# A change to a kernel

A Trainium2 kernel in Tile. Each change is traced through the code before it is run; then its result is given, and at the end why.

## The inputs

From the reference program:

~~~python
D_MODEL = 1024
BATCH = 1
SEQ = 512
DEPTH = 1
CHUNK = 64
ROPE_THETA = 10000.0
RMS_EPS = 1e-6
NEG_INF = -1e30
A_HEADS = 8
A_HEAD_DIM = 64
A_WIDTH = A_HEADS * A_HEAD_DIM
IDX_HEADS = 8
IDX_DIM = 64
IDX_ROPE_DIM = 32
TOPK_MAX = 256
SPARSE_Q_BLOCK = 32
B_HEADS = 8
B_NOPE_DIM = 64
B_ROPE_DIM = 32
B_QK_DIM = B_NOPE_DIM + B_ROPE_DIM
B_V_DIM = 64
B_WIDTH = B_HEADS * B_V_DIM
Q_LORA = 384
KV_LORA = 256
DENSE_Q_BLOCK = 128
D_MIX = A_WIDTH + B_WIDTH
IN_SPLITS = (A_WIDTH, A_WIDTH, A_WIDTH, A_WIDTH, IDX_HEADS * IDX_DIM, IDX_DIM, IDX_HEADS,
             Q_LORA, KV_LORA, B_ROPE_DIM, B_WIDTH)
D_IN = 4 * A_WIDTH + IDX_HEADS * IDX_DIM + IDX_DIM + IDX_HEADS + Q_LORA + KV_LORA + B_ROPE_DIM + B_WIDTH
kernel_name = "hybrid_dsa_mla_parallel_heads"
_drawn_inputs = setup_inputs
def setup_inputs(seed: int = 0) -> dict:
    key = jax.random.key(seed)
    ks = jax.random.split(key, 12)
    f32 = jnp.float32
    def gain(k, n):
        return 1.0 + 0.02 * jax.random.normal(k, (DEPTH, n), f32)
    x = jax.random.normal(ks[0], (BATCH, SEQ, D_MODEL), f32)
    norm_gain = gain(ks[1], D_MODEL)
    w_in = jax.random.normal(ks[2], (DEPTH, D_MODEL, D_IN), f32) * D_MODEL ** -0.5
    a_q_norm = gain(ks[3], A_HEAD_DIM)
    a_k_norm = gain(ks[4], A_HEAD_DIM)
    b_q_latent_norm = gain(ks[5], Q_LORA)
    b_kv_latent_norm = gain(ks[6], KV_LORA)
    w_uq = jax.random.normal(ks[7], (DEPTH, Q_LORA, B_HEADS * B_QK_DIM), f32) * Q_LORA ** -0.5
    w_ukv = jax.random.normal(ks[8], (DEPTH, KV_LORA, B_HEADS * (B_NOPE_DIM + B_V_DIM)), f32) * KV_LORA ** -0.5
    b_q_norm = gain(ks[9], B_QK_DIM)
    b_k_norm = gain(ks[10], B_QK_DIM)
    w_out = jax.random.normal(ks[11], (DEPTH, D_MIX, D_MODEL), f32) * D_MIX ** -0.5
    return {"x": x, "norm_gain": norm_gain, "w_in": w_in, "a_q_norm": a_q_norm,
            "a_k_norm": a_k_norm, "b_q_latent_norm": b_q_latent_norm,
            "b_kv_latent_norm": b_kv_latent_norm, "w_uq": w_uq, "w_ukv": w_ukv,
            "b_q_norm": b_q_norm, "b_k_norm": b_k_norm, "w_out": w_out}
def setup_inputs(seed=0):
    import zlib
    import numpy as np
    out = dict(_drawn_inputs(seed))
    spreads = {}
    factors = {'norm_gain': 6.317,
     'a_q_norm': 8.0,
     'a_k_norm': 8.0,
     'b_q_latent_norm': 8.0,
     'b_kv_latent_norm': 8.0,
     'b_q_norm': 8.0,
     'b_k_norm': 8.0}
    for name, (base, spread) in spreads.items():
        noise = np.random.default_rng([zlib.crc32(name.encode()), seed]).standard_normal(out[name].shape)
        drawn = base * np.exp(spread * noise) if base else spread * noise
        out[name] = __import__('jax').numpy.asarray(drawn.astype(out[name].dtype))
    for name, factor in factors.items():
        out[name] = (out[name] * factor).astype(out[name].dtype)
    return out
~~~

## The kernel

This version passes the check below.

~~~python
from contextlib import ExitStack
import numpy as np
import concourse.bass as bass
import concourse.tile as tile
from concourse import mybir
from concourse._compat import with_exitstack
F32 = mybir.dt.float32
F32R = mybir.dt.float32r
AF = mybir.ActivationFunctionType
OP = mybir.AluOpType
AX = mybir.AxisListType
S = 512
D = 1024
NT = S // 128
EPS = 1e-6
NEG = -1e30
TOPK = 128
COL = {"q_a": 0, "k_a": 512, "v_a": 1024, "g_a": 1536, "q_i": 2048, "k_i": 2560,
       "c_q": 2632, "c_kv": 3016, "k_rope": 3272, "g_b": 3304}
def constants():
    pos = np.arange(S, dtype=np.float32)
    def table(d):
        half = d // 2
        freqs = np.power(10000.0, -np.arange(half) * 2.0 / d).astype(np.float32)
        ang = (pos[:, None] * freqs[None, :]).astype(np.float64)
        c, s = np.cos(ang), np.sin(ang)
        t = np.stack([np.concatenate([c, c], 1), np.concatenate([-s, s], 1)], 1)
        return t.reshape(NT, 128, 2, d).transpose(1, 2, 0, 3).reshape(128, -1).astype(np.float32)
    q = np.arange(128)
    mask = np.where((q[None, :] // 64) <= (q[:, None] // 64), 0.0, NEG).astype(np.float32)
    wide = np.concatenate([np.zeros((128, 384), np.float32), mask], 1)
    return np.ascontiguousarray(
        np.concatenate([table(64), table(32), np.eye(128, dtype=np.float32), wide], 1))
AHEAD = 8
BANKS = {"mm": 3, "tr": 2, "sc": 2, "pv": 1}
LAG_KI = 7500
LAG_SMALL = 2500
LAG_QI = 3000
LAG_SCALE = 3000
LAG_QA = 12000
LAG_KA = 10500
KEEP_QI = 5
KEEP_GATE = 9
KEEP_QK = 9
KEEP_LATENT = 9
TK = (5, 2, 8, 9, 14, 4)
I0, I1, I2 = 9, 5, 20
B1, B2, B3, B4 = 84, 23, 11, 7
A0, A1, OA = 2, 62, 18
W_A = (3, 2, 2)
STEPS_B = [("q", 0, 3), ("t", 1, 2), ("q", 0, 2), ("v", -2, 0), ("p", -1, 0), ("q", 0, 1), ("v", -2, 1),
           ("t", 1, 1), ("q", 0, 0), ("p", -1, 1), ("t", 1, 0), ("p", -1, 2)]
STEPS_A = [("q", 0, 3), ("q", 0, 2), ("v", -2, 0), ("v", -2, 1), ("q", 0, 1), ("p", -1, 1), ("p", -1, 0),
           ("q", 0, 0), ("p", -1, 2)]
DRAIN_B = [("p", 0, 2), ("v", -1, 0), ("p", 0, 0), ("v", -1, 1), ("p", 0, 1), ("v", 0, 0), ("v", 0, 1)]
DRAIN_A = [("v", -1, 0), ("p", 0, 0), ("v", -1, 1), ("p", 0, 1), ("v", 0, 0), ("p", 0, 2), ("v", 0, 1)]
TURN_BANK = ("pv", "tr", "tr")
PT_BANK_B = ("tr", "mm", "tr")
PT_BANK_A = ("mm", "tr", "tr")
Z_POOL_B, Z_POOL_A = (1, 3), (3, 0)
@with_exitstack
def layer(ctx: ExitStack, tc: tile.TileContext, x, norm_gain, w_in, a_q_norm, a_k_norm, b_q_latent,
          b_kv_latent, w_uq, w_ukv, b_q_norm, b_k_norm, w_out, cst, out):
    nc = tc.nc
    P = ctx.enter_context(tc.tile_pool(name="sb", bufs=1))
    PS = ctx.enter_context(tc.tile_pool(name="ps", bufs=1, space=bass.MemoryType.PSUM))
    ctx.enter_context(tc.manual_schedule(engines={mybir.EngineType.PE}))
    E = lambda e: nc.gpsimd if e == "P" else nc.vector
    BUFS = {"tmp": 5, "sml": 12, "b8": 4, "qk8": 4, "V": 2, "gm": 11, "bk": 2, "bq": 2, "pt2": 4, "pt1": 4, "wst": 3, "wh": 9,
            "wl": 9, "z0": 2, "z1": 2, "z2": 2, "z3": 2, "m8": 4}
    def sb(tag, shape, dt=F32, name=None):
        return P.tile(list(shape), dt, name=name or tag, tag=tag, bufs=BUFS[tag])
    def tmp(shape=(128, 512)):
        return sb("tmp", shape)
    def small(n):
        return sb("sml", (128, n))
    def psum(tag):
        return PS.tile([128, 512], F32, name=tag, tag=tag, bufs=BANKS[tag])
    def f32(ap):
        return ap.bitcast(F32)
    def rows(ap, n):
        return bass.AP(tensor=ap.tensor, offset=ap.offset, ap=[[0, 128], [1, n]])
    def tok(t):
        return slice(t * 128, t * 128 + 128)
    clock = [0.0]
    waiting = []
    def matmul(o, l, r, start, stop):
        nc.tensor.matmul(o, l, r, start=start, stop=stop)
        clock[0] += max(r.shape[-1], 128) * 0.417
    def transpose(o, i, idn):
        nc.tensor.transpose(o, i, idn)
        clock[0] += 107.0
    def later(ns, fn):
        waiting.append((clock[0] + ns, len(waiting), fn))
    def tick():
        while True:
            due = [w for w in waiting if w[0] <= clock[0]]
            if not due:
                return
            w = min(due, key=lambda e: e[:2])
            waiting.remove(w)
            w[2]()
    def settle():
        while waiting:
            w = min(waiting, key=lambda e: e[:2])
            waiting.remove(w)
            w[2]()
    def run(g):
        for _ in g:
            tick()
    def take(g, n):
        for _ in range(n):
            if next(g, None) is None:
                return
            yield 1
    def weave(*streams):
        live = [[g, n, 0] for g, n in streams]
        while live:
            s = min(live, key=lambda e: e[2] / e[1])
            if next(s[0], None) is None:
                live.remove(s)
            s[2] += 1
            tick()
    def low(g, offset):
        while True:
            with tc.high_priority(offset=-offset):
                if next(g, None) is None:
                    return
            yield 1
    def mm3(o, lh, ll, rh, rl, first, last):
        matmul(o, lh, rh, first, False)
        matmul(o, lh, rl, False, False)
        matmul(o, ll, rh, False, last)
    def mm2(o, l, rh, rl, first, last):
        matmul(o, l, rh, first, False)
        matmul(o, l, rl, False, last)
    xv = x.rearrange("(t p) d -> p t d", p=128)
    xin = [sb("qk8", (128, 2, D), name=f"xin{i}") for i in range(2)]
    ident = P.tile([128, 128], F32, name="ident")
    grow = tmp((16, 128))
    wst = sb("qk8", (128, 8, 104), name="smw")
    wv = w_in.rearrange("(k p) c -> p k c", p=128)
    SWH, SWL = sb("V", (128, 8, 104), F32R, "swh"), sb("V", (128, 8, 104), F32R, "swl")
    for t in range(NT):
        nc.sync.dma_start(xin[t // 2][:, t % 2], xv[:, t])
        if t == NT - 1:
            for a in range(0, 8, 4):
                ks = slice(a, a + 4)
                nc.sync.dma_start(wst[:, ks, 0:32], wv[:, ks, 3272:3304])
                nc.sync.dma_start(wst[:, ks, 32:104], wv[:, ks, 2560:2632])
                nc.scalar.copy(SWH[:, ks], wst[:, ks])
                nc.gpsimd.tensor_tensor(SWL[:, ks], wst[:, ks], f32(SWH[:, ks]), op=OP.subtract)
        if t == 1:
            nc.sync.dma_start(ident, cst[:, 768:896])
            nc.sync.dma_start(grow[0:8], norm_gain.rearrange("(k p) -> k p", p=128))
            nc.sync.dma_start(grow[8:11], b_q_latent.rearrange("(k p) -> k p", p=128))
            nc.sync.dma_start(grow[11:13], b_kv_latent.rearrange("(k p) -> k p", p=128))
    nhalf = P.tile([128, 8], F32, name="nhalf")
    nc.gpsimd.memset(nhalf, -0.5)
    ones = P.tile([128, 1], F32, name="ones")
    nc.gpsimd.memset(ones, 1.0)
    def rsqrt(dst, src):
        nc.gpsimd.tensor_tensor(dst, src, nhalf[:, :src.shape[-1]], op=OP.pow)
    copies, subs, used = [], [], [0]
    def first(ins, m):
        for c in copies[used[0] + 1 + m:]:
            tc.add_manual_dep(c.ins, ins.ins.name, mybir.DependencyInfo(
                mybir.DependencyClass.NoSync, mybir.DependencyReason.DATA), reason="order")
    plan, where, done = [], {}, []
    IN = {"q_a": 0, "k_a": 512, "v_a": 1024, "g_a": 1536, "q_i": 2048, "g_b": 3304}
    def weight(name, eng="P", high="A"):
        part = None
        if "/" in name:
            name, part = name.split("/")
        if name in IN:
            w, k0, k1, c, n = w_in, 0, 8, IN[name], 512
        elif name == "c_q":
            w, k0, k1, c, n = w_in, 0, 8, 2632, 384
        elif name == "c_kv":
            w, k0, k1, c, n = w_in, 0, 8, 3016, 256
        elif name[:3] == "ukv":
            w, k0, k1, c, n = w_ukv, 0, 2, 512 * int(name[3]), 512
        elif name[:2] == "uq":
            w, k0, k1, c, n = w_uq, 0, 3, 384 * int(name[2]), 384
        else:
            k0, k1 = {"ob": (4, 8), "oa": (0, 3), "oz": (3, 4)}[name[:2]]
            w, c, n = w_out, 512 * int(name[2]), 512
        ks = list(range(k0, k1))
        if part:
            a, b = part.split(":")
            ks = ks[int(a):int(b)]
        for i, k in enumerate(ks):
            where[name, k - k0] = len(plan)
            plan.append((w, k, c, n, eng[i % len(eng)], high[i % len(high)]))
    def chunk(w, k, c, n, eng, he):
        st = sb("wst", (128, n))
        nc.sync.dma_start(st, w[k * 128:(k + 1) * 128, c:c + n])
        h = sb("wh", (128, n), F32R)
        l = sb("wl", (128, n), F32R)
        if he == "A":
            copies.append(nc.scalar.copy(h, st))
        else:
            E(he).tensor_copy(h, st)
        i = E(eng).tensor_tensor(l, st, f32(h), op=OP.subtract)
        if eng == "P":
            subs.append(i)
        return h, l
    def wt(name, i):
        j = where[name, i]
        used[0] = max(used[0], j)
        while len(done) < min(len(plan), j + AHEAD):
            done.append(chunk(*plan[len(done)]))
        return done[j]
    weight("q_i", "PPPD")
    weight("c_kv", "P")
    weight("c_q", "D")
    for n in ("g_b/0:2", "ukv0", "g_b/2:3", "uq0", "g_b/3:5", "ukv1", "g_b/5:6", "uq1", "g_b/6:8"):
        weight(n, "P")
    for n in ("g_a", "q_a", "k_a", "v_a", "ob0", "ob1", "oa0", "oa1", "oz0", "oz1"):
        weight(n, *{'oa1': ('PPPD', 'AD'), 'oz1': ('PPPD',), 'oa0': ('PPD',)}.get(n, "P"))
    def tok_jobs(name, nk, lh, ll, n, tiles, use, c=0):
        def job(t):
            def step(a, k):
                h, l = wt(name, k)
                mm3(a[:, :n], lh(k)[:, tok(t)], ll(k)[:, tok(t)], h[:, c:c + n], l[:, c:c + n], k == 0, k == nk - 1)
            return nk, step, lambda a: use(t, a)
        return [job(t) for t in tiles]
    def feat_jobs(name, nk, rh, rl, tiles, use):
        def job(c, m):
            def step(a, k):
                h, l = name(k) if callable(name) else wt(name, k)
                mm3(a[:m], h[:, c:c + m], l[:, c:c + m], rh(k), rl(k), k == 0, k == nk - 1)
            return nk, step, lambda a: use((c, m), a)
        return [job(c, m) for c, m in tiles]
    def stream(jobs, group=2, banks=("mm",), skew=True):
        order, start = [], 0
        for i, (nk, _, _) in enumerate(jobs):
            s = start if skew else start - start % nk
            order += [(s + k, i, k) for k in range(nk)]
            start += nk / group
        acc = {}
        for _, i, k in sorted(order):
            nk, step, use = jobs[i]
            if k == 0:
                acc[i] = psum(banks[i % len(banks)])
            step(acc[i], k)
            if k == nk - 1:
                use(acc.pop(i))
            yield 1
    gains = P.tile([128, 13], F32, name="gains")
    XH = [sb("b8", (128, 4, S), F32R, f"xh{i}") for i in range(2)]
    XL = [sb("b8", (128, 4, S), F32R, f"xl{i}") for i in range(2)]
    def xh(k):
        return XH[k // 4][:, k % 4]
    def xl(k):
        return XL[k // 4][:, k % 4]
    for t in range(NT):
        xt = xin[t // 2][:, t % 2]
        r = small(4)
        sq = tmp(), tmp()
        nc.scalar.activation(sq[0], xt[:, 0:512], AF.Square, scale=D ** -0.5, accum_out=r[:, 0:1])
        nc.vector.tensor_tensor_reduce(sq[1], xt[:, 512:], xt[:, 512:], 1.0 / D, EPS, OP.mult, OP.add, r[:, 1:2])
        nc.vector.tensor_tensor(r[:, 2:3], r[:, 0:1], r[:, 1:2], op=OP.add)
        rsqrt(r[:, 3:4], r[:, 2:3])
        w = D // 2 if t == NT - 1 else D
        for a in range(0, D, w):
            xs = xt[:, a:a + w]
            nc.vector.tensor_scalar(xs, xs, r[:, 3:4], None, op0=OP.mult)
    gp = psum("pv")
    transpose(gp[:, :13], grow[:13], ident[:13, :13])
    nc.scalar.copy(gains, gp[:, :13])
    xb = {}
    def x_turn(t):
        hf = t // 2
        if t % 2 == 0:
            xb[hf] = [psum(b) for b in (("tr", "tr", "sc", "sc"), ("mm", "mm", "mm", "tr"))[hf]]
        for k in range(8):
            c = (k % 2) * 256 + (t % 2) * 128
            transpose(xb[hf][k // 2][:, c:c + 128], xin[hf][:, t % 2, k * 128:k * 128 + 128], ident)
        for k in range(8 if t % 2 else 0):
            p = xb[hf][k // 2][:, (k % 2) * 256:(k % 2) * 256 + 256]
            h, l = [f(k)[:, hf * 256:hf * 256 + 256] for f in (xh, xl)]
            nc.scalar.activation(h, p, AF.Copy, scale=gains[:, k:k + 1])
            nc.vector.scalar_tensor_tensor(l, p, gains[:, k:k + 1], f32(h), op0=OP.mult, op1=OP.subtract)
    cs32 = P.tile([128, 2, NT, 32], F32, name="cs32")
    wide = P.tile([128, 512], F32, name="wide")
    gb = P.tile([128, 2, 96], F32, name="gb")
    ga = P.tile([128, 2, 64], F32, name="ga")
    def table(dst, raw, g, d):
        h = d // 2
        nc.gpsimd.tensor_tensor(dst[:, 0], raw[:, 0], g[:, None, :].to_broadcast([128, NT, d]), op=OP.mult)
        for a, b in ((0, h), (h, 0)):
            nc.gpsimd.tensor_tensor(dst[:, 1, :, a:a + h], raw[:, 1, :, a:a + h],
                                    g[:, None, b:b + h].to_broadcast([128, NT, h]), op=OP.mult)
    TB = [P.tile([128, 2, NT, 32], F32, name=f"tb{i}") for i in range(2)]
    TA = [P.tile([128, 2, NT, 64], F32, name=f"ta{i}") for i in range(2)]
    gqk = P.tile([128, 64], F32, name="gqk")
    def tables():
        raw = tmp((128, 2, NT, 64))
        nc.sync.dma_start(raw, cst[:, 0:512])
        for i in range(2):
            table(TB[i], cs32, gb[:, i, 64:96], 32)
        nc.gpsimd.tensor_tensor(gqk, gb[:, 0, 0:64], gb[:, 1, 0:64], op=OP.mult)
        for i in range(2):
            table(TA[i], raw, ga[:, i], 64)
    def halves(ap):
        return ap.rearrange("p h (s d) -> p h s d", s=2)
    def rope_mul(m1, m2, src, tab, t, heads, d):
        h = d // 2
        nc.vector.tensor_tensor(
            halves(m2), halves(src)[:, :, ::-1, :],
            tab[:, 1, t].rearrange("p (s d) -> p s d", s=2)[:, None].to_broadcast([128, heads, 2, h]), op=OP.mult)
        nc.vector.tensor_tensor(m1, src, tab[:, 0, t][:, None, :].to_broadcast([128, heads, d]), op=OP.mult)
    def split(h, l, p):
        nc.scalar.copy(h, p)
        return nc.vector.tensor_tensor(l, p, f32(h), op=OP.subtract)
    sm = P.tile([128, NT, 104], F32, name="sm")
    KIH = sb("z3", (128, S), F32R, "kih")
    KIL = sb("z3", (128, S), F32R, "kil")
    def use_small(_, a):
        st = tmp()
        nc.scalar.copy(st[:104], a[:104])
        def turn():
            p = psum("tr")
            for t in range(NT):
                transpose(p[:, t * 104:t * 104 + 104], st[:104, tok(t)], ident[:104, :104])
            nc.scalar.copy(sm.rearrange("p t c -> p (t c)"), p[:, :416])
            kid = tmp((128, NT, 128))
            k4 = kid.rearrange("p t (u d) -> p t u d", u=2)
            m = tmp((128, 2, NT, 32))
            src = sm[:, :, 32:64]
            nc.vector.tensor_tensor(m[:, 0], src, cs32[:, 0], op=OP.mult)
            nc.vector.tensor_tensor(halves(m[:, 1]), halves(src)[:, :, ::-1, :], halves(cs32[:, 1]), op=OP.mult)
            for u in range(2):
                nc.vector.tensor_tensor(k4[:, :, u, 0:32], m[:, 0], m[:, 1], op=OP.add)
                nc.vector.tensor_copy(k4[:, :, u, 32:64], sm[:, :, 64:96])
            def turn2():
                p = psum("tr")
                for t in range(NT):
                    transpose(p[:, tok(t)], kid[:, t], ident)
                split(KIH, KIL, p)
            later(LAG_KI, turn2)
        later(LAG_SMALL, turn)
    cq, ckv, cqs, ckvs = [], [], [], []
    def latent(a, gcol, hl, sqs, tag):
        h = sb(tag, (128, S), F32R, "lath")
        l = sb(tag, (128, S), F32R, "latl")
        sq = tmp()
        g = gains[:, gcol + len(hl):gcol + len(hl) + 1]
        nc.scalar.activation(sq, a, AF.Square)
        first(nc.scalar.activation(h, a, AF.Copy, scale=g), KEEP_LATENT)
        nc.vector.scalar_tensor_tensor(l, a, g, f32(h), op0=OP.mult, op1=OP.subtract)
        if sqs:
            nc.gpsimd.tensor_tensor(sqs[0], sqs[0], sq, op=OP.add)
        else:
            sqs.append(sq)
        hl.append((h, l))
    def lat_q(_, a):
        latent(a, 8, cq, cqs, "gm")
    def lat_kv(_, a):
        latent(a, 11, ckv, ckvs, "pt2")
    for t in range(NT):
        x_turn(t)
    sm_acc = psum("pv")
    def small_step(hf, k):
        c = slice(hf * 256, hf * 256 + 256)
        mm3(sm_acc[:104, c], SWH[:, k], SWL[:, k], xh(k)[:, c], xl(k)[:, c], k == 0, k == 7)
    for k in range(8):
        small_step(0, k)
    qi_ = stream(tok_jobs("q_i", 8, xh, xl, 512, [1, 2, 3], lambda t, a: use_qi(t, a)), 3, skew=True)
    for k in range(8):
        small_step(1, k)
        run(take(qi_, 1))
        if k == 2:
            nc.sync.dma_start(cs32, cst[:, 512:768])
    nc.sync.dma_start(wide, cst[:, 896:1408])
    for i, (b, a) in enumerate(((b_q_norm, a_q_norm), (b_k_norm, a_k_norm))):
        nc.sync.dma_start(gb[:, i], rows(b, 96))
        nc.sync.dma_start(ga[:, i], rows(a, 64))
    use_small(None, sm_acc)
    HALF = slice(0, 64), slice(64, 128)
    QI = [sb("qk8", (128, 4, 384), F32R, f"qi{u}") for u in range(2)]
    def use_qi(t, a):
        q = tmp()
        q3 = q.rearrange("p (h d) -> p h d", h=8)
        m = tmp((128, 8, 32))
        first(nc.scalar.copy(q, a), KEEP_QI)
        rope_mul(q3[:, :, 0:32], m, q3[:, :, 0:32], cs32, t, 8, 32)
        nc.vector.tensor_tensor(q3[:, :, 0:32], q3[:, :, 0:32], m, op=OP.add)
        def turn():
            p = psum("tr")
            for h in range(4):
                transpose(p[:, tok(h)], q[:, tok(h)], ident)
            p3 = p.rearrange("p (h c) -> p h c", h=4)
            for u in range(2):
                a, b = QI[u][HALF[u], :, tok(t - 1)], QI[u][HALF[1 - u], :, tok(t - 1)]
                split(a, b, p3[HALF[u]])
        later(LAG_QI, turn)
    run(qi_)
    with tc.issue_after(subs[-1].ins):
        tables()
    dve = [None]
    masks = {0: wide[:, 384:512]}
    ACC = {t: P.tile([128, (t + 1) * 128], F32, name=f"acc{t}") for t in (1, 2, 3)}
    def index():
        for t in (3, 2, 1):
            n = (t + 1) * 128
            acc = masks[t] = ACC[t]
            for h in range(8):
                u = h % 2
                p = psum(("sc", "tr")[h % 2])
                matmul(p[:, :n], QI[u][:, h // 2, tok(t - 1)], KIH[:, :n], True, False)
                matmul(p[:, :n], QI[u][HALF[u], h // 2, tok(t - 1)], KIL[HALF[u], :n], False, True)
                r = tmp()
                nc.scalar.activation(r[:, :n], p[:, :n], AF.Relu)
                w = sm[:, t, 96 + h:97 + h]
                if h == 0:
                    nc.vector.tensor_scalar(acc, r[:, :n], w, None, op0=OP.mult)
                else:
                    nc.vector.scalar_tensor_tensor(acc, r[:, :n], w, acc, op0=OP.mult, op1=OP.add)
                yield 1
            dve[0] = nc.vector.scalar_tensor_tensor(acc, acc, 512 ** -0.5, wide[:, 512 - n:], op0=OP.mult, op1=OP.add).ins
    def topk():
        for _ in range(TOPK // 8):
            for t in (3, 2, 1):
                with tc.issue_after(dve[0]):
                    m = sb("m8", (128, 8))
                    nc.vector.max(m, masks[t])
                    dve[0] = nc.vector.match_replace(masks[t], m, masks[t], -3e38).ins
                yield 1
        for t in (1, 2, 3):
            nc.vector.tensor_scalar(masks[t], masks[t], -2e38, NEG, op0=OP.is_gt, op1=OP.mult)
    ix = index()
    lkv = stream(feat_jobs("c_kv", 8, xh, xl, [(0, 128), (128, 128)], lat_kv), 2, ("pv", "mm"), False)
    lq = stream(feat_jobs("c_q", 8, xh, xl, [(0, 128), (128, 128), (256, 128)], lat_q), 3, ("mm",), True)
    run(take(lkv, I0))
    weave((lkv, 16 - I0), (take(ix, I1), I1))
    weave((take(lq, I2), I2), (ix, 24 - I1))
    tk = topk()
    rl = P.tile([128, 8], F32, name="rl")
    rl2 = P.tile([128, 8], F32, name="rl2")
    kr = P.tile([128, NT, 32], F32, name="kr")
    kb = P.tile([128, NT], F32, name="kb")
    def latent_scales():
        pss = psum("mm")
        for i, s in enumerate((cqs[0], ckvs[0])):
            for t in range(NT):
                nc.tensor.matmul(pss[:, 4 * i + t:4 * i + t + 1], s[:, tok(t)], ones, start=True, stop=True)
        t8 = small(8)
        nc.vector.tensor_scalar(t8[:, 0:4], pss[:, 0:4], 1.0 / 384, EPS, op0=OP.mult, op1=OP.add)
        nc.vector.tensor_scalar(t8[:, 4:8], pss[:, 4:8], 1.0 / 256, EPS, op0=OP.mult, op1=OP.add)
        rsqrt(rl, t8)
        nc.vector.scalar_tensor_tensor(rl2, rl, 1.0 / 96, rl, op0=OP.mult, op1=OP.mult)
    weave((lq, 24 - I2), (take(tk, TK[0]), TK[0]))
    gA, gB = [], []
    def gate_jobs(name, res):
        def use(_, a):
            g = sb("gm", (128, S), name="gate")
            first(nc.scalar.activation(g, a, AF.Tanh, scale=0.5), KEEP_GATE)
            dve[0] = nc.vector.scalar_tensor_tensor(g, g, 1.0, a, op0=OP.add, op1=OP.mult).ins
            nc.gpsimd.tensor_scalar(g, g, 0.5, 0.0, op0=OP.mult, op1=OP.add)
            res.append(g)
        return feat_jobs(name, 8, xh, xl, [(i * 128, 128) for i in range(4)], use)
    gb_ = stream(gate_jobs("g_b", gB), 4, ("mm", "mm", "tr", "pv"), False)
    later(LAG_SCALE, latent_scales)
    weave((take(gb_, 8), 8), (take(tk, TK[1]), TK[1]))
    settle()
    sq = tmp((128, 2, NT, 32))
    ssr = small(4)
    src = sm[:, :, 0:32]
    nc.scalar.activation(sq[:, 0], src, AF.Square)
    nc.vector.tensor_reduce(ssr, sq[:, 0], axis=AX.X, op=OP.add)
    nc.vector.tensor_scalar(kb, ssr, 1.0 / 96, EPS, op0=OP.mult, op1=OP.add)
    nc.vector.tensor_tensor(kr, src, TB[1][:, 0], op=OP.mult)
    nc.vector.tensor_tensor(halves(sq[:, 1]), halves(src)[:, :, ::-1, :], halves(TB[1][:, 1]), op=OP.mult)
    nc.vector.tensor_tensor(kr, kr, sq[:, 1], op=OP.add)
    KST, VB, QST = {}, {}, {}
    nqb = P.tile([128, NT, 8], F32, name="nqb")
    def up_kv(hf):
        K = KST[hf] = sb("qk8", (128, NT, 4, 96), name="kst")
        V = VB[hf] = sb("V", (128, NT, 4, 128), F32R, "vb")
        def use(t, a):
            a3 = a.rearrange("p (h d) -> p h d", h=4)
            sq = tmp((128, 4, 64))
            r = small(8)
            nc.scalar.activation(sq, a3[:, :, 0:64], AF.Square)
            nc.scalar.activation(V[:, t, :, 0:64], a3[:, :, 64:128], AF.Copy, scale=rl[:, 4 + t:5 + t])
            nc.scalar.copy(K[:, t, :, 0:64], a3[:, :, 0:64])
            nc.vector.tensor_reduce(r[:, 0:4], sq, axis=AX.X, op=OP.add)
            nc.vector.tensor_scalar(r[:, 0:4], r[:, 0:4], rl2[:, 4 + t:5 + t], kb[:, t:t + 1], op0=OP.mult, op1=OP.add)
            nc.vector.scalar_tensor_tensor(V[:, t, :, 64:128], a3[:, :, 64:128], rl[:, 4 + t:5 + t],
                                           f32(V[:, t, :, 0:64]), op0=OP.mult, op1=OP.subtract)
            rsqrt(r[:, 4:8], r[:, 0:4])
            nc.gpsimd.tensor_tensor(K[:, t, :, 64:96], kr[:, t][:, None, :].to_broadcast([128, 4, 32]),
                                    r[:, 4:8][:, :, None].to_broadcast([128, 4, 32]), op=OP.mult)
            nc.vector.tensor_scalar(r[:, 0:4], r[:, 4:8], rl[:, 4 + t:5 + t], None, op0=OP.mult)
            nc.vector.tensor_tensor(K[:, t, :, 0:64], K[:, t, :, 0:64],
                                    r[:, 0:4][:, :, None].to_broadcast([128, 4, 64]), op=OP.mult)
        yield from stream(tok_jobs(f"ukv{hf}", 2, lambda k: ckv[k][0], lambda k: ckv[k][1], 512, range(NT), use), 1, ("sc",))
    def up_q(hf):
        Q = QST[hf] = sb("qk8", (128, NT, 4, 96), name="qst")
        def use(t, a):
            a3 = a[:, :384].rearrange("p (h d) -> p h d", h=4)
            sq = tmp((128, 4, 96))
            r = small(8)
            m = tmp((128, 4, 32))
            nc.scalar.activation(sq, a3, AF.Square)
            rope_mul(Q[:, t, :, 64:96], m, a3[:, :, 64:96], TB[0], t, 4, 32)
            nc.vector.tensor_tensor(Q[:, t, :, 0:64], a3[:, :, 0:64], gqk[:, None, :].to_broadcast([128, 4, 64]), op=OP.mult)
            nc.vector.tensor_reduce(r[:, 0:4], sq, axis=AX.X, op=OP.add)
            nc.vector.tensor_scalar(r[:, 0:4], r[:, 0:4], rl2[:, t:t + 1], EPS, op0=OP.mult, op1=OP.add)
            rsqrt(r[:, 4:8], r[:, 0:4])
            nc.vector.tensor_scalar(nqb[:, t, hf * 4:hf * 4 + 4], r[:, 4:8], rl[:, t:t + 1], -(96 ** -0.5),
                                    op0=OP.mult, op1=OP.mult)
            nc.gpsimd.tensor_tensor(Q[:, t, :, 64:96], Q[:, t, :, 64:96], m, op=OP.add)
        yield from stream(tok_jobs(f"uq{hf}", 3, lambda k: cq[k][0], lambda k: cq[k][1], 384, range(NT), use), 1, ("sc",))
    def up(hf):
        yield from up_kv(hf)
        yield from up_q(hf)
    weave((up(0), 20), (take(gb_, 12), 12), (take(tk, TK[2]), TK[2]))
    weave((up(1), 20), (gb_, 12), (take(tk, TK[3]), TK[3]))
    PTB = [[(0, 0), (0, 1), (0, 2), (0, 3)], [(1, 1), (1, 2), (1, 3), (3, 3)], [(2, 2), (2, 3)]]
    def attention(heads, turn, score, mask, nq, V, gate, finish):
        Z, PT, OV = {}, {}, {}
        def qk(h, t):
            n = (t + 1) * 128
            sc = psum("sc")
            score(h, t, sc[:, :n], n)
            z = Z[h, t] = sb(f"z{t}", (128, n))
            r = small(4)
            dve[0] = nc.vector.tensor_tensor_reduce(z, sc[:, :n], mask(t), nq(h, t), 3e38, OP.add, OP.min, r[:, 0:1]).ins
            nc.scalar.activation(z, z, AF.Exp, bias=r[:, 0:1], scale=-1.0, accum_out=r[:, 1:2])
            nc.vector.reciprocal(r[:, 2:3], r[:, 1:2])
            if t in (Z_POOL_B if turn else Z_POOL_A):
                nc.gpsimd.tensor_scalar(z, z, r[:, 2:3], 0.0, op0=OP.mult, op1=OP.add)
            else:
                nc.scalar.activation(z, z, AF.Copy, scale=r[:, 2:3])
        def pt(h, b):
            p = psum((PT_BANK_B if turn else PT_BANK_A)[b])
            n = len(PTB[b]) * 128
            for i, (j, t) in enumerate(PTB[b]):
                transpose(p[:, tok(i)], Z[h, t][:, tok(j)], ident)
            tag = "pt2" if n == 512 else "pt1"
            ph, pl = sb(tag, (128, n), F32R, "ph"), sb(tag, (128, n), F32R, "pl")
            split(ph, pl, p[:, :n])
            PT[h, b] = ph, pl
        def pv(h, part):
            v = [V(h, j) for j in range(NT)]
            if part == 0:
                OV[h] = psum("pv")
                mm2(OV[h], v[0], *PT[h, 0], True, False)
                return
            o = OV[h]
            h1, l1 = PT[h, 1]
            mm2(o[:, 128:], v[1], h1[:, :384], l1[:, :384], False, False)
            mm2(o[:, 256:], v[2], *PT[h, 2], False, False)
            mm2(o[:, 384:], v[3], h1[:, 384:], l1[:, 384:], False, True)
            if h % 2 == 0:
                OV["ov"] = tmp()
            ov = OV["ov"]
            d, s = (slice(0, 64), slice(64, 128)) if h % 2 == 0 else (slice(64, 128), slice(0, 64))
            nc.scalar.copy(ov[d], o[s])
            nc.vector.tensor_tensor(ov[d], o[d], ov[d], op=OP.add)
            if h % 2:
                eng = nc.vector if not turn and h == n - 1 else (nc.vector if turn else nc.gpsimd)
                eng.tensor_tensor(ov, ov, gate(h // 2), op=OP.mult)
                mh, ml = finish(h // 2)
                nc.scalar.copy(mh, ov)
                eng.tensor_tensor(ml, ov, f32(mh), op=OP.subtract)
        a, n = heads[0], heads[-1] + 1
        fns = dict(q=qk, t=turn, v=pv, p=pt)
        def ops(i):
            for f, d, x in STEPS_B if turn else STEPS_A:
                yield fns[f], i + d, x
        def drain():
            h = n - 1
            for f, d, x in DRAIN_B if turn else DRAIN_A:
                yield fns[f], h + d, x
        for i in range(a, n + 1):
            for f, h, x in ops(i) if i < n else drain():
                if a <= h < n:
                    f(h, x)
                    yield 1
    BT = {}
    def turn_b(h, w):
        src, ts = (KST, range(NT)) if w == 2 else (QST, (2 * w, 2 * w + 1))
        n = len(ts) * 128
        p = psum(TURN_BANK[w])
        for i, t in enumerate(ts):
            transpose(p[:96, tok(i)], src[h // 4][:, t, h % 4], ident)
        hl = sb("bk" if w == 2 else "bq", (96, 2, n), F32R, "bhl")
        split(hl[:, 0], hl[:, 1], p[:96, :n])
        BT[h, w] = hl[:, 0], hl[:, 1]
    def score_b(h, t, o, n):
        (qh, ql), (kh, kl) = BT[h, t // 2], BT[h, 2]
        mm3(o, qh[:, tok(t % 2)], ql[:, tok(t % 2)], kh[:, :n], kl[:, :n], True, True)
    MB = {}
    def finish_b(p):
        if p == 3:
            hl = sb("bk", (128, 2, S), F32R, "mb")
            MB[p] = hl[:, 0], hl[:, 1]
        else:
            MB[p] = [sb("gm", (128, S), F32R, x) for x in ("mbh", "mbl")]
        return MB[p]
    att_b = attention(range(8), turn_b, score_b, lambda t: wide[:, 512 - (t + 1) * 128:], lambda h, t: nqb[:, t, h:h + 1],
                      lambda h, j: VB[h // 4][:, j, h % 4], lambda p: gB[p], finish_b)
    A = {}
    DUP = lambda b, a: nc.sync.dma_start(f32(b), f32(a))
    nqa = P.tile([128, NT, 8], F32, name="nqa")
    def proj(name, tab):
        def use(t, a):
            q, m = tmp((128, 8, 64)), tmp((128, 8, 64))
            r = small(16)
            first(nc.scalar.copy(q, a.rearrange("p (h d) -> p h d", h=8)), KEEP_QK)
            nc.scalar.activation(m, q, AF.Square)
            nc.vector.tensor_reduce(r[:, 0:8], m, axis=AX.X, op=OP.add)
            nc.vector.tensor_scalar(r[:, 0:8], r[:, 0:8], 1.0 / 64, EPS, op0=OP.mult, op1=OP.add)
            rsqrt(r[:, 8:16], r[:, 0:8])
            rope_mul(q, m, q, tab, t, 8, 64)
            (nc.gpsimd if name == "q_a" else nc.vector).tensor_tensor(q, q, m, op=OP.add)
            if name == "q_a":
                dve[0] = nc.vector.tensor_scalar(nqa[:, t], r[:, 8:16], -0.125, None, op0=OP.mult).ins
            else:
                dve[0] = nc.vector.tensor_tensor(q, q, r[:, 8:16][:, :, None].to_broadcast([128, 8, 64]), op=OP.mult).ins
            def turn():
                p = psum("tr")
                q2 = q.rearrange("p h d -> p (h d)")
                for i in range(4):
                    transpose(p[:, tok(i)], q2[:, tok(i)], ident)
                if name not in A:
                    A[name] = [sb("qk8", (128, 4, S), F32R, f"{name}{u}") for u in range(2)]
                p3 = p.rearrange("p (h c) -> p h c", h=4)
                if name == "k_a":
                    if t == 0:
                        A["kl"] = [sb("bk", (128, 4, 256), F32R, "kl")]
                    elif t > 1:
                        A["kl"].append(sb("bq", (128, 4, 128), F32R, "kl"))
                    kl = A["kl"][t // 2][:, :, tok(t)] if t < 2 else A["kl"][t - 1]
                for u in range(2):
                    a, b = [A[name][u][HALF[v], :, tok(t)] for v in (u, 1 - u)]
                    if name == "q_a":
                        split(a, b, p3[HALF[u]])
                    else:
                        split(a, kl[HALF[u]], p3[HALF[u]])
                        DUP(b, a)
            later(LAG_QA if name == 'q_a' else LAG_KA, turn)
        return tok_jobs(name, 8, xh, xl, 512, range(NT), use)
    VA = {}
    def proj_v():
        def use(t, a):
            a3 = a.rearrange("p (h d) -> p h d", h=8)
            if t % 2 == 0:
                VA[t // 2] = sb("V", (128, 2, 8, 128), F32R, "va")
            v = VA[t // 2][:, t % 2]
            dve[0] = split(v[:, :, 0:64], v[:, :, 64:128], a3).ins
        return tok_jobs("v_a", 8, xh, xl, 512, range(NT), use)
    fb = stream(gate_jobs("g_a", gA) + proj("q_a", TA[0]) + proj("k_a", TA[1]) + proj_v(), skew=True)
    for i, w in enumerate((2, 1, 0)):
        run(take(fb, W_A[i]))
        turn_b(0, w)
    run(take(fb, 8 - sum(W_A)))
    weave((take(att_b, B1), B1), (take(fb, 56), 56), (take(tk, TK[4]), TK[4]))
    weave((att_b, 100 - B1), (take(fb, B2), B2))
    weave((take(fb, 40 - B2 - 8 + B3), 32 - B2 + B3), (take(tk, TK[5]), TK[5]))
    weave((take(fb, 32 - B3 - B4), 32 - B3 - B4), (tk, 48 - sum(TK)))
    MAH = sb("b8", (128, 4, S), F32R, "mah")
    MAL = sb("b8", (128, 4, S), F32R, "mal")
    def score_a(h, t, o, n):
        g, u = h // 2, h % 2
        q, k, r = A["q_a"][u], A["k_a"][u], HALF[u]
        matmul(o, q[:, g, tok(t)], k[:, g, :n], True, False)
        for i, l in enumerate(A["kl"][:max(t, 1)]):
            c, m = (0, 256)[i > 0] + 128 * max(i - 1, 0), l.shape[-1]
            m = min(m, n - c)
            matmul(o[:, c:c + m], q[r, g, tok(t)], l[r, g, :m], False, i == max(t, 1) - 1)
    att_a = attention(range(8), None, score_a, lambda t: masks[t], lambda h, t: nqa[:, t, h:h + 1],
                      lambda h, j: VA[j // 2][:, j % 2, h], lambda p: gA[p], lambda p: (MAH[:, p], MAL[:, p]))
    OB = [sb("b8", (128, NT, 512), name="ob") for _ in range(2)]
    ov_ = out.rearrange("(t p) d -> p t d", p=128)
    for c in range(2):
        for t in range(NT):
            nc.sync.dma_start(OB[c][:, t], xv[:, t, c * 512:c * 512 + 512])
    def out_part(name, nk, mh, ml, last=False):
        jobs = []
        def job(c, t, a, n):
            def use(t, p):
                o = OB[c][:, t, a:a + n]
                nc.vector.tensor_tensor(o, p[:, :n], o, op=OP.add)
                if last:
                    nc.sync.dma_start(ov_[:, t, c * 512 + a:c * 512 + a + n], o)
            return tok_jobs(f"{name}{c}", nk, mh, ml, n, [t], use, a)
        for c in range(2):
            for t in range(NT):
                if last and c == 1 and t == NT - 1:
                    jobs += job(c, t, 0, 256) + job(c, t, 256, 256)
                else:
                    jobs += job(c, t, 0, 512)
        yield from stream(jobs, skew=False)
    weave((fb, B4), (take(att_a, A0), A0))
    weave((take(att_a, A1 - A0), A1 - A0), (out_part("ob", 4, lambda k: MB[k][0], lambda k: MB[k][1]), 32))
    weave((att_a, 72 - A1), (out_part("oa", 3, lambda k: MAH[:, k], lambda k: MAL[:, k]), OA))
    run(out_part("oz", 1, lambda k: MAH[:, 3], lambda k: MAL[:, 3], True))
_INS = ["x", "norm_gain", "w_in", "a_q_norm", "a_k_norm", "b_q_latent_norm", "b_kv_latent_norm", "w_uq", "w_ukv",
        "b_q_norm", "b_k_norm", "w_out"]
def kernel(**inputs):
    import concourse.bacc as _bacc
    from concourse.bass_utils import run_bass_kernel_spmd as _run
    nc = _bacc.Bacc("TRN2", target_bir_lowering=False, num_devices=1)
    arrays, args = {}, []
    for name in _INS:
        a = np.ascontiguousarray(inputs[name])[0]
        arrays[f"in_{name}"] = a
        args.append(nc.dram_tensor(f"in_{name}", a.shape, mybir.dt.from_np(a.dtype), kind="ExternalInput").ap())
    c = constants()
    arrays["cst"] = c
    args.append(nc.dram_tensor("cst", c.shape, mybir.dt.from_np(c.dtype), kind="ExternalInput").ap())
    args.append(nc.dram_tensor("out", (S, D), F32, kind="ExternalOutput").ap())
    with tile.TileContext(nc, schedule_with_timeline_sim=True) as tc:
        layer(tc, *args)
    r = _run(nc, [arrays], core_ids=[0])
    return r.results[0]["out"].reshape(1, S, D)
~~~

## The check

Each version is built for the chip and then run in the instruction-level simulator with its race detector on. The run must end, and the outputs must be finite and agree with the reference within bounds. A version can fail by a data race, a semaphore race, a deadlock, NaN or inf, wrong values, a read of memory that it has not written, or a refusal by the build. The simulator fills memory that was never written with NaN and refuses most reads of bytes that still belong to an earlier tile. Tile gives a tile its slot at its first write; tiles of one tag take their slots in the order in which the code first writes them, while other ready work may be reordered; a deadlock over slots is found when the kernel is built.

## Change 1, to the kernel above

~~~diff
--- before.py
+++ after.py
@@ -31,7 +31,7 @@
     wide = np.concatenate([np.zeros((128, 384), np.float32), mask], 1)
     return np.ascontiguousarray(
         np.concatenate([table(64), table(32), np.eye(128, dtype=np.float32), wide], 1))
-AHEAD = 8
+AHEAD = 6
 BANKS = {"mm": 3, "tr": 2, "sc": 2, "pv": 1}
 LAG_KI = 7500
 LAG_SMALL = 2500
@@ -66,8 +66,8 @@
     PS = ctx.enter_context(tc.tile_pool(name="ps", bufs=1, space=bass.MemoryType.PSUM))
     ctx.enter_context(tc.manual_schedule(engines={mybir.EngineType.PE}))
     E = lambda e: nc.gpsimd if e == "P" else nc.vector
-    BUFS = {"tmp": 5, "sml": 12, "b8": 4, "qk8": 4, "V": 2, "gm": 11, "bk": 2, "bq": 2, "pt2": 4, "pt1": 4, "wst": 3, "wh": 9,
-            "wl": 9, "z0": 2, "z1": 2, "z2": 2, "z3": 2, "m8": 4}
+    BUFS = {"tmp": 5, "sml": 12, "b8": 4, "qk8": 4, "V": 2, "gm": 11, "bq": 2, "pt2": 4, "pt1": 4, "wst": 3, "wh": 7,
+            "wl": 7, "z0": 2, "z1": 2, "z2": 2, "z3": 2, "m8": 4}
     def sb(tag, shape, dt=F32, name=None):
         return P.tile(list(shape), dt, name=name or tag, tag=tag, bufs=BUFS[tag])
     def tmp(shape=(128, 512)):
@@ -410,7 +410,7 @@
                 u = h % 2
                 p = psum(("sc", "tr")[h % 2])
                 matmul(p[:, :n], QI[u][:, h // 2, tok(t - 1)], KIH[:, :n], True, False)
-                matmul(p[:, :n], QI[u][HALF[u], h // 2, tok(t - 1)], KIL[HALF[u], :n], False, True)
+                matmul(p[:, :n], QI[u][:, h // 2, tok(t - 1)], KIL[:, :n], False, True)
                 r = tmp()
                 nc.scalar.activation(r[:, :n], p[:, :n], AF.Relu)
                 w = sm[:, t, 96 + h:97 + h]
@@ -582,13 +582,17 @@
                     f(h, x)
                     yield 1
     BT = {}
+    KL = [P.tile([128, 4, S], F32R, name=f"kl{u}") for u in range(2)]
     def turn_b(h, w):
         src, ts = (KST, range(NT)) if w == 2 else (QST, (2 * w, 2 * w + 1))
         n = len(ts) * 128
         p = psum(TURN_BANK[w])
         for i, t in enumerate(ts):
             transpose(p[:96, tok(i)], src[h // 4][:, t, h % 4], ident)
-        hl = sb("bk" if w == 2 else "bq", (96, 2, n), F32R, "bhl")
+        if w == 2:
+            hl = KL[0].rearrange("p g c -> p (g c)")[:96, h % 2 * 1024:h % 2 * 1024 + 1024].rearrange("p (u c) -> p u c", u=2)
+        else:
+            hl = sb("bq", (96, 2, n), F32R, "bhl")
         split(hl[:, 0], hl[:, 1], p[:96, :n])
         BT[h, w] = hl[:, 0], hl[:, 1]
     def score_b(h, t, o, n):
@@ -597,8 +601,7 @@
     MB = {}
     def finish_b(p):
         if p == 3:
-            hl = sb("bk", (128, 2, S), F32R, "mb")
-            MB[p] = hl[:, 0], hl[:, 1]
+            MB[p] = [sb("bq", (128, S), F32R, x) for x in ("mbh", "mbl")]
         else:
             MB[p] = [sb("gm", (128, S), F32R, x) for x in ("mbh", "mbl")]
         return MB[p]
@@ -630,19 +633,15 @@
                 if name not in A:
                     A[name] = [sb("qk8", (128, 4, S), F32R, f"{name}{u}") for u in range(2)]
                 p3 = p.rearrange("p (h c) -> p h c", h=4)
-                if name == "k_a":
-                    if t == 0:
-                        A["kl"] = [sb("bk", (128, 4, 256), F32R, "kl")]
-                    elif t > 1:
-                        A["kl"].append(sb("bq", (128, 4, 128), F32R, "kl"))
-                    kl = A["kl"][t // 2][:, :, tok(t)] if t < 2 else A["kl"][t - 1]
                 for u in range(2):
                     a, b = [A[name][u][HALF[v], :, tok(t)] for v in (u, 1 - u)]
                     if name == "q_a":
                         split(a, b, p3[HALF[u]])
                     else:
-                        split(a, kl[HALF[u]], p3[HALF[u]])
+                        la, lb = [KL[u][HALF[v], :, tok(t)] for v in (u, 1 - u)]
+                        split(a, la, p3[HALF[u]])
                         DUP(b, a)
+                        DUP(lb, la)
             later(LAG_QA if name == 'q_a' else LAG_KA, turn)
         return tok_jobs(name, 8, xh, xl, 512, range(NT), use)
     VA = {}
@@ -667,12 +666,9 @@
     MAL = sb("b8", (128, 4, S), F32R, "mal")
     def score_a(h, t, o, n):
         g, u = h // 2, h % 2
-        q, k, r = A["q_a"][u], A["k_a"][u], HALF[u]
-        matmul(o, q[:, g, tok(t)], k[:, g, :n], True, False)
-        for i, l in enumerate(A["kl"][:max(t, 1)]):
-            c, m = (0, 256)[i > 0] + 128 * max(i - 1, 0), l.shape[-1]
-            m = min(m, n - c)
-            matmul(o[:, c:c + m], q[r, g, tok(t)], l[r, g, :m], False, i == max(t, 1) - 1)
+        q = A["q_a"][u]
+        matmul(o, q[:, g, tok(t)], A["k_a"][u][:, g, :n], True, False)
+        matmul(o, q[:, g, tok(t)], KL[u][:, g, :n], False, True)
     att_a = attention(range(8), None, score_a, lambda t: masks[t], lambda h, t: nqa[:, t, h:h + 1],
                       lambda h, j: VA[j // 2][:, j % 2, h], lambda p: gA[p], lambda p: (MAH[:, p], MAL[:, p]))
     OB = [sb("b8", (128, NT, 512), name="ob") for _ in range(2)]
~~~

### Trace

1. Hunks in order.
 - `AHEAD` 8 → 6.
 - `BUFS`: tag `bk` removed, `wh` and `wl` 9 → 7 slots.
 - `index`: the second matmul takes all 128 partitions of `QI[u]` and `KIL`.
 - New `KL[0]`, `KL[1]`, [128, 4, 512] F32R. `turn_b` with w == 2 writes a view of `KL[0]` chosen by `h % 2`.
 - `finish_b(3)`: two `bq` tiles instead of one `bk` tile.
 - `proj` turn for `k_a`: low parts go to `KL[u]`, plus a second `DUP`.
 - `score_a`: two full matmuls instead of one full and up to three narrow ones.

2. Space. `KL` adds 2 × 4 × 512 × 4 = 16384 B per partition. `bk` had two slots of 2 × 512 × 4 = 4096 B, so 8192 B go. `wh` and `wl` lose 4 slots of 2048 B, another 8192 B. `bq` keeps its maximum of 2048 B (2 × 256 × 4 before, 512 × 4 now). The net change is 0 B, so the total stays that of the version that builds.

3. Index matmul. `QI[u]` holds the high part in `HALF[u]` and the low part in the other half. `kid` is written for u = 0 and 1 alike, so `KIL` has the same 64 rows in both halves. The product becomes qh·kl + ql·kl, which only adds a small correct term. Both halves of `QI[u]` were already read by the first matmul. Closed.

4. `KL[0]` view in `turn_b`. The flattened row has 2048 elements; h even takes 0:1024, h odd takes 1024:2048, each seen as [96, 2, 512]. Head h+2 overwrites head h. `STEPS_B` writes head i+1 while head i is being scored, so two halves suffice, and `BT[h, 2]` is read before head h+2 is turned. Does a `k_a` turn overwrite `KL[0]` before head 7's scores are emitted? `k_a` starts at `fb` step 64. Its t = 0 accumulator ends near step 80, and `LAG_KA` = 10500 ns is about 16 further steps of 640 ns. `att_b` ends within the weave that takes `fb` to step 87. The turn is emitted after that, and Tile orders the write behind the reads. Closed.

5. `KL` for attention A. `split(a, la, ...)` writes `HALF[u]`, and `DUP(lb, la)` fills the other half, both sides with 64 partitions and equal shapes. `score_a` then computes (qh + ql)·kh + (qh + ql)·kl, `start` on the first full matmul and stop on the second, over the same columns. All four `tok(t)` are written before the heads that read them in program order. Closed.

6. `finish_b(3)`. Two `bq` slots of 2048 B; head 7's two `bq` tiles have their last reads in its own score steps, before `finish_b(3)`. The `kl` tiles that formerly followed in `bq` are gone. Closed.

7. Weight slots. Question: do 7 slots hold every chunk that must live at once? `wt` returns `done[j]`, and `where[name, k]` gives one chunk per (name, k), so every job of a name reads the same tiles and nothing reloads them. A slot is free only after the last reader of its tile.

8. `q_i`: `stream(..., 3, skew=True)`, nk = 8, three jobs, starts 0, 2.67, 5.33. Chunk 0 is last read at 5.33; chunk 7 is first read at 7. Live chunks stay within 7. `c_kv` and `g_b` use `skew=False`; starts within a group fall together (0, 0 and 0, 0, 0, 0), so each chunk is spent at once. `c_q` has the `q_i` pattern. These close with 7.

9. `fb = stream(gate_jobs("g_a", gA) + proj(...) ..., skew=True)` has the default group 2, so `start += 8 / 2`. The four `g_a` jobs start at 0, 4, 8, 12 and all read the eight chunks G..G+7.
 - position 0: job 0 reads G.
 - position 4: job 0 reads G+4, job 1 reads G.
 - position 6: job 0 reads G+6, job 1 reads G+2.
 - position 7: job 0 reads G+7 for the first time.
 - position 8: job 2 reads G.
 - position 12: job 3 reads G, its last reader.
 - position 14: job 3 reads G+2; position 18: G+6.

10. At position 7 the tiles G..G+6 all have readers still to come: seven live tiles in seven slots. G+7 is the eighth. Its `nc.scalar.copy(h, st)` needs a `wh` slot, the one of G, which is released only after the matmul at position 12. TensorE order is the written one, since `tc.manual_schedule(engines={mybir.EngineType.PE})` covers it, and the Trainium skill's TensorE page says matmuls start and complete in program order. So the matmul at position 7 waits for G+7, G+7 waits for position 12, and position 12 stands behind position 7: a cycle.

11. Does 9 agree with this reading? There G+8 is first read at position 16, and G+9 at 17 wants the slot of G, freed after 12. G+8+m at 16+m wants the slot of G+m-1, last read at 11+m. No cycle, and the eight chunks of one name fit. `AHEAD` only sets how early a chunk is written into the code; with 6 the chunk G+7 is emitted at position 2, which does not shorten the life of G. No choice among slots helps, because the count is 8 against 7. `q_a`, `k_a` and `v_a` have the same pattern.

12. Weighing. The index term, the `KL` views, the duplicate DMAs and the space sum all close. The slot shortage at `g_a` position 7 is independent of timing and is met when the build allocates slots, before anything is simulated. The forecast is a deadlock over the `wh`/`wl` slots.

Verdict before the run: it deadlocks (chance of passing: 3 in 100).

### Result

The version deadlocked.

~~~text
DeadlockException: Deadlock detected!
Tile ob_3213 (needed by I-3215, InstDMACopy from kernel.py::678) is waiting for a slot of tag 'b8' of pool 'sb' (bufs=4); all of that tag's slots are held by xh0_91, xh1_92, xl0_93, xl1_94.
Tile wh_1593 (needed by I-1595, InstTensorCopy from kernel.py::201) is waiting for a slot of tag 'wh' (without tag= or offset=, a tile's tag is its name) of pool 'sb' (bufs=7); all of that tag's slots are held by wh_1379, wh_1385, wh_1391, wh_1397, wh_1484, wh_1575, wh_1584.
Tile wst_1635 (needed by I-1636, InstDMACopy from kernel.py::197) is waiting for a slot of tag 'wst' (without tag= or offset=, a tile's tag is its name) of pool 'sb' (bufs=3); all of that tag's slots are held by wst_1591, wst_1607, wst_1616.
If the tiles on a line above must be live at the same time, raise bufs= for their tag or give some of them another tag.
  line 714, in kernel: with tile.TileContext(nc, schedule_with_timeline_sim=True) as tc:
~~~

## Trying a fix

Step 10 found it: wh_1593 is g_a's eighth chunk, and the seven named holders are its first seven. The `wst` and `b8` lines follow from it. The repair supplies eight `wh` and `wl` slots, paid for by early tables borrowing the space of `KL[1]`.

~~~diff
--- before.py
+++ after.py
@@ -67,6 +67,6 @@
     ctx.enter_context(tc.manual_schedule(engines={mybir.EngineType.PE}))
     E = lambda e: nc.gpsimd if e == "P" else nc.vector
-    BUFS = {"tmp": 5, "sml": 12, "b8": 4, "qk8": 4, "V": 2, "gm": 11, "bq": 2, "pt2": 4, "pt1": 4, "wst": 3, "wh": 7,
-            "wl": 7, "z0": 2, "z1": 2, "z2": 2, "z3": 2, "m8": 4}
+    BUFS = {"tmp": 5, "sml": 12, "b8": 4, "qk8": 4, "V": 2, "gm": 11, "bq": 2, "pt2": 4, "pt1": 4, "wst": 3, "wh": 8,
+            "wl": 8, "z0": 2, "z1": 2, "z2": 2, "z3": 2, "m8": 4}
     def sb(tag, shape, dt=F32, name=None):
         return P.tile(list(shape), dt, name=name or tag, tag=tag, bufs=BUFS[tag])
@@ -283,8 +283,13 @@
             nc.scalar.activation(h, p, AF.Copy, scale=gains[:, k:k + 1])
             nc.vector.scalar_tensor_tensor(l, p, gains[:, k:k + 1], f32(h), op0=OP.mult, op1=OP.subtract)
-    cs32 = P.tile([128, 2, NT, 32], F32, name="cs32")
+    early = P.tile([128, 1088], F32, name="early", tag="kl1")
+    def pair(a, n):
+        return early[:, a:a + n].rearrange("p (u c) -> p u c", u=2)
+    def rope_table(a):
+        return pair(a, 256).rearrange("p u (t d) -> p u t d", t=NT)
+    cs32 = rope_table(0)
     wide = P.tile([128, 512], F32, name="wide")
-    gb = P.tile([128, 2, 96], F32, name="gb")
-    ga = P.tile([128, 2, 64], F32, name="ga")
+    gb = pair(768, 192)
+    ga = pair(960, 128)
     def table(dst, raw, g, d):
         h = d // 2
@@ -293,5 +298,5 @@
             nc.gpsimd.tensor_tensor(dst[:, 1, :, a:a + h], raw[:, 1, :, a:a + h],
                                     g[:, None, b:b + h].to_broadcast([128, NT, h]), op=OP.mult)
-    TB = [P.tile([128, 2, NT, 32], F32, name=f"tb{i}") for i in range(2)]
+    TB = [rope_table(256 + 256 * i) for i in range(2)]
     TA = [P.tile([128, 2, NT, 64], F32, name=f"ta{i}") for i in range(2)]
     gqk = P.tile([128, 64], F32, name="gqk")
@@ -373,5 +378,5 @@
         run(take(qi_, 1))
         if k == 2:
-            nc.sync.dma_start(cs32, cst[:, 512:768])
+            nc.sync.dma_start(early[:, 0:256], cst[:, 512:768])
     nc.sync.dma_start(wide, cst[:, 896:1408])
     for i, (b, a) in enumerate(((b_q_norm, a_q_norm), (b_k_norm, a_k_norm))):
@@ -583,5 +588,5 @@
                     yield 1
     BT = {}
-    KL = [P.tile([128, 4, S], F32R, name=f"kl{u}") for u in range(2)]
+    KL = [P.tile([128, 4, S], F32R, name=f"kl{u}", tag=f"kl{u}") for u in range(2)]
     def turn_b(h, w):
         src, ts = (KST, range(NT)) if w == 2 else (QST, (2 * w, 2 * w + 1))
~~~

Eight slots hold G..G+7, and G+8 at position 16 takes the slot freed after 12. Two slots add 4096 B; `cs32`, `TB`, `gb` and `ga` give back 4352 B, so the net is 256 B less. Their last readers stand in `index`, `tables` and `up_q`, before the first `k_a` turn writes `KL[1]`. The risks are the packed views and a value fault in the `KL` halves that the deadlock hid. Chance of passing: 85 in 100.

The patched version passed the check.

The run confirms, off a chip, that eight `wh` and `wl` slots close the deadlock; the patch cures it. It gives up one slot of each tag's saving. The `KL` views, the shared `kl1` slot and the wider matmuls were tested together. One forecast phrase, "Their last readers stand in `index`", is wrong: `index` reads none of them. `cs32` is last read in `use_qi` or `tables`, `TB[1]` in the `kr` lines.

## Why change 1 failed

The rule comes from the starts in `stream` and the written order of TensorE: if the first job reads its last chunk before the last job has read the first chunk, every chunk of the name needs its own slot. For `g_a` that is eight. `AHEAD` sets only how early a chunk is emitted. Before the change, `"wh": 9` and `"wl": 9` protected these lines, with one slot to spare.

On a chip. The build stops while the instructions are being ordered, so no program exists and nothing reaches a chip.

The trace in hindsight. The forecast was right, by the right cause; steps 9 and 10 decided it. Step 4 has two false counts. "`k_a` starts at `fb` step 64": with skew, jobs 0 to 6 and half of job 7 give 60 yields before position 32, so the first `k_a` step is the 62nd. "ends near step 80": its eighth is the 75th. The step's closure survives, because `att_b` has 93 steps, 84 are taken earlier, and the last score of head 7 is the 84th. Step 8 left out `ukv` and `uq`, which stay live beside `g_b`. The first run stopped at the slots; in the patched version the `KL` views and the second `DUP` of change 1 ran and passed.

To carry over. When a weight pool's `bufs` shrinks and TensorE is held to the written order, count per skewed stream the chunks live when the first job reads its last chunk: if the last job starts after that read, all `nk` chunks need slots at once, whatever the prefetch depth.
